# Decoder layer with paged latent attention, gated delta rule and feed-forward

A Trainium2 kernel in Tile, and a series of changes to it. Each change is traced through the code, then its result is given.

The kernel runs one decoder layer on 512 prompt tokens and 8 sample tokens, 520 columns in all, with most products split into a high and a low float32r part. A first loop projects tiles of the input and interleaves two Python generators with its matmuls: latent_heads, and convolve for the previous tile. The main loop then walks 128 steps n over a paged latent cache that indirect DMAs on the GpSimd queue gather into a ring of raw tiles. At each step it also advances mixers(), a filler generator that runs project_qkv and then interleaves delta_rule with prompt_heads. Tile derives every semaphore from the order in which these generators trace their instructions, so a read must be traced after the write that it needs and before the write that replaces it.

## The inputs

The reference program's inputs, by name, type and shape:

~~~text
x_prompt: float32 [1, 512, 1024]
x_sample: float32 [8, 1, 1024]
cache_ckv: float32 [1, 320, 128, 256]
cache_krope: float32 [1, 320, 128, 32]
state_gdn: float32 [1, 8, 8, 64, 64]
state_conv: float32 [1, 8, 3, 1536]
page_table: int32 [8, 32]
p_prompt: float32 [1, 1, 512, 256]
p_sample: float32 [1, 8, 1, 256]
g_attn: float32 [1, 1024]
w_in: float32 [1, 1024, 2736]
w_conv: float32 [1, 4, 1536]
gdn_a_log: float32 [1, 8]
gdn_dt_bias: float32 [1, 8]
g_gdn_out: float32 [1, 64]
g_q_a: float32 [1, 384]
w_q_b: float32 [1, 384, 768]
g_q_nope: float32 [1, 64]
g_q_rope: float32 [1, 32]
g_kv_a: float32 [1, 256]
g_k_rope: float32 [1, 32]
w_kv_b: float32 [1, 256, 1024]
g_k_nope: float32 [1, 64]
w_o: float32 [1, 1024, 1024]
g_ffn: float32 [1, 1024]
w_ffn_gate: float32 [1, 1024, 2816]
w_ffn_up: float32 [1, 1024, 2816]
w_ffn_down: float32 [1, 2816, 1024]
g_ple: float32 [1, 1024]
w_ple_gate: float32 [1, 1024, 1024]
w_ple_proj: float32 [1, 256, 1024]
~~~

## The kernel

This version passes the check below. Parts that the changes do not touch are left out, as marked.

~~~python
import numpy as np
from contextlib import ExitStack
import concourse.bass as bass
import concourse.tile as tile
from concourse import mybir
F32 = mybir.dt.float32
F32R = mybir.dt.float32r
I32 = mybir.dt.int32
AF = mybir.ActivationFunctionType
ALU = mybir.AluOpType
AX = mybir.AxisListType
PSUM = bass.MemoryType.PSUM
DRAM = bass.MemoryType.DRAM
P = 128
TC = dict(schedule_with_timeline_sim=True)
D = 1024
SEQ = 512
NB = 8
NT = SEQ + NB
HN = NT // 2
H = 8
DFF = 2816
CONV = 1536
EPS = 1e-6
SCALE = 96 ** -0.5
NEG = -1.0e30
NTL = 33
C_ID, C_MI, C_MS, C_CM = 0, 128, 192, 256
C_COS, C_SIN, C_TRI, C_BLK = 384, 464, 544, 672
C_SEL, C_Z, C_PM, C_MB, C_BO, C_BD, C_PAD, C_S2 = 800, 808, 936, 937, 945, 1073, 1077, 1078
C_W = C_S2 + 512
# ... lines 32 to 59 left out
def kern(tc, I, O, dbg=None, stop=99):
# ... lines 61 to 63 left out
    def pool(name, bufs=1, space=None, side=None):
        kw = dict(name=name, bufs=bufs)
        if side is not None:
            kw["side"] = side
        if space is not None:
            kw["space"] = space
        return tc.tile_pool(**kw)
    def debug(name, ap):
        if dbg is not None:
            dbg(name, ap)
    def f(t):
        return t.bitcast(F32)
    def bc(ap, n):
        ap = ap.unsqueeze(ap.ndim)
        return ap.to_broadcast(list(ap.shape[:-1]) + [n])
# ... lines 79 to 94 left out
    def load_w(wp, src, k, n, name, bufs_raw=3, tag="w", bufs=2):
        raw = wp.tile([P, k, n], F32, tag=tag + "raw", name=name + "_r", bufs=bufs_raw)
        nc.sync.dma_start(raw, src.rearrange("(k p) n -> p k n", p=P))
        return split_w(wp, raw, k, n, name, tag, bufs)
    def split_w(wp, raw, k, n, name, tag="w", bufs=2):
        hi = wp.tile([P, k, n], F32R, tag=tag + "hi", name=name + "_h", bufs=bufs)
        lo = wp.tile([P, k, n], F32R, tag=tag + "lo", name=name + "_l", bufs=bufs)
        sc.activation(hi, raw, AF.Copy)
        gp.tensor_tensor(out=lo, in0=raw, in1=f(hi), op=ALU.subtract)
        return hi, lo
    dram = ctx.enter_context(pool("dram", 1, DRAM))
# ... lines 106 to 111 left out
    def mm2(name):
        return ps_mm.tile([P, 2, 512], F32, tag="mm", name=name)
    def psc(name):
        return ps_c.tile([P, 512], F32, tag="psc", name=name)
    def pss(name):
        return ps_s.tile([P, 512], F32, tag="pss", name=name)
    def psf(q, name):
        return ps_f[q].tile([P, 512], F32, tag=f"psf{q}", name=name)
    pdc = ExitStack()
    dcp = pdc.enter_context(pool("dcp"))
    pst = ExitStack()
    stp = pst.enter_context(pool("stp", side="right"))
    kq = stp.tile([P, 2, 4, NT], F32, name="kq")
    oTm = stp.tile([P, 4, NT], F32, name="oTm")
# ... lines 126 to 128 left out
    k_nat = midp.tile([P, 4, 512], F32, name="k_nat")
    v_nat = midp.tile([P, 4, 512], F32, name="v_nat")
    ss_k = midp.tile([P, 4, 8], F32, name="ss_k")
    ss_q = midp.tile([P, 4, 8], F32, name="ss_q")
    ctail = midp.tile([P, 12, 11], F32, name="ctail")
    ysm = midp.tile([P, 12, 8], F32, name="ysm")
    px = ExitStack()
    xp = px.enter_context(pool("xp", side="right"))
    xh = xp.tile([P, 8, NT], F32R, name="xh")
    xl = xp.tile([P, 8, NT], F32R, name="xl")
    rb = xp.tile([P, NT], F32, name="rb")
    rin = xp.tile([P, 5], F32, name="rin")
    wkh = dcp.tile([P, 2, 2, 264], F32R, name="wkh")
    wkl = dcp.tile([P, 2, 2, 264], F32R, name="wkl")
    qah = dcp.tile([P, 2, 2, 8, 4], F32R, name="qah")
    qal = dcp.tile([P, 2, 2, 8, 4], F32R, name="qal")
    bd = dcp.tile([P, 8, 4, 8], F32, name="bd")
    s_new = dcp.tile([P, 8], F32, name="s_new")
    cnew = dcp.tile([NB, 256], F32, name="cnew")
    ab = dcp.tile([P, 5, 16], F32, name="ab")
    idx = dcp.tile([P, 64], I32, name="idx")
    xT_d = dram.tile([P, 8, NT], F32, name="xT_d")
    zs_d = dram.tile([P, 4, NT], F32, name="zs_d")
    q_d = dram.tile([P, 4, 8, 96], F32, name="q_d")
    k_d = dram.tile([P, 4, 8, 96], F32, name="k_d")
    v_d = dram.tile([P, 4, 8, 2, 64], F32, name="v_d")
# ... lines 155 to 157 left out
    natB = m0.tile([P, 5, 304], F32, name="natB")
    natA = m0.tile([P, 5, 384], F32, name="natA")
# ... lines 160 to 164 left out
    warm = keep.tile([P, 1], F32, name="warm")
    gp.memset(warm, 0.0)
    sc.activation(warm, warm, AF.Copy)
    cst = keep.tile([P, C_S2], F32, name="cst")
# ... lines 169 to 171 left out
    def load_x(t):
        xn.append(xq.tile([P, D], F32, tag="xn", name=f"xn{t}", bufs=5))
        src = I["x_prompt"][0, t * P:(t + 1) * P, :] if t < 4 else I["x_sample"].rearrange("b o d -> (b o) d")
        nc.sync.dma_start(xn[t] if t < 4 else xn[t][:NB], src)
    R_GF, R_GP, R_GQ, R_GO, R_WC = 0, 8, 16, 19, 20
    NR = R_WC + 48
    rows = nj.tile([NR, P], F32, name="rows")
    ga8 = nj.tile([8, P], F32, name="ga8")
    ga = keep.tile([P, 8], F32, name="ga")
# ... lines 181 to 187 left out
    for lab, n_ in (("B", 304), ("A", 384)):
        wAB[lab] = (nw.tile([P, 8, n_], F32R, name=f"w{lab}_h"), nw.tile([P, 8, n_], F32R, name=f"w{lab}_l"))
    def load_nat(lab, q):
        hi, lo = wAB[lab]
        n_ = hi.shape[-1]
        raw = nx.tile([P, 4, n_], F32, tag="wraw", name=f"w{lab}{q}_r", bufs=2)
        ks = slice(q * 4 * P, (q + 1) * 4 * P)
        if lab == "B":
            nc.sync.dma_start(raw[:, :, 0:288], w_in[ks, 2448:2736].rearrange("(k p) n -> p k n", p=P))
            nc.sync.dma_start(raw[:, :, 288:304], w_in[ks, CONV:CONV + 16].rearrange("(k p) n -> p k n", p=P))
        else:
            nc.sync.dma_start(raw, w_in[ks, 2064:2448].rearrange("(k p) n -> p k n", p=P))
        k4 = slice(q * 4, q * 4 + 4)
        sc.activation(hi[:, k4], raw, AF.Copy)
        gp.tensor_tensor(out=lo[:, k4], in0=raw, in1=f(hi)[:, k4], op=ALU.subtract)
    load_nat("B", 0)
    load_x(1)
# ... lines 205 to 215 left out
    cols = keep.tile([P, NR], F32, name="cols")
# ... lines 217 to 220 left out
    def wtap(i, j):
        return cols[:, R_WC + 12 * j + i:R_WC + 12 * j + i + 1]
    nc.sync.dma_start(cst[:, P:C_S2], I["cst"][:, P:C_S2])
    V_Q, V_KN, V_KR, V_KV, V_AL, V_DT = 0, 96, 160, 192, 448, 456
    vecs = keep.tile([P, 464], F32, name="vecs")
# ... lines 226 to 230 left out
    st = m0.tile([P, 3, 5], F32, name="st")
    st0 = m0.tile([P, 3, 5], F32, name="st0")
    st1 = m0.tile([P, 3, 5], F32, name="st1")
    rst = m0.tile([P, 3, 5], F32, name="rst")
    ve.memset(st, 1.0)
    ssx = m0.tile([P, 5], F32, name="ssx")
    r0 = m0.tile([P, 5], F32, name="r0")
    r1 = m0.tile([P, 5], F32, name="r1")
    ve.memset(ssx, 1.0)
    for t in range(5):
# ... lines 241 to 246 left out
        xg = nx.tile([P, 8, P], F32, tag="xg", name=f"xg{t}", bufs=1)[:, :, :m]
# ... lines 248 to 250 left out
        xr = nx.tile([P, 8, P], F32, tag="junk", name=f"xr{t}", bufs=2)[:, :, :m]
        ve.tensor_copy(xr, p3)
        nc.sync.dma_start(xT_d[:, :, ts_], xr)
    for lab in ("B", "A"):
        for t in range(5) if lab == "A" else ():
            m = P if t < 4 else NB
            junk = nj.tile([P, D], F32, tag="junk2", name=f"junk{t}", bufs=1)
# ... lines 258 to 261 left out
        for t in range(5):
# ... lines 263 to 270 left out
            for q, c0, c1 in parts:
                junk = nj.tile([P, 384], F32, tag="jk", name=f"jk{lab}{t}{q}", bufs=1)
                sc.activation(junk[:m, :c1 - c0], nat[:m, t, c0:c1], AF.Square, accum_out=st[:m, q, t:t + 1])
    prb = mm2("ps_rb")
    for t in range(5):
        n = P if t < 4 else NB
        dg = m0.tile([P, P], F32, tag="dg", name=f"dg{t}", bufs=1)
# ... lines 278 to 284 left out
    ptT = m0.tile([4, 64], I32, name="ptT")
    ptf = m0.tile([4, 64], F32, name="ptf")
# ... lines 287 to 292 left out
    wkT = mb.tile([P, 4, 256], F32, name="wkT")
    qs = mb.tile([NB, 8, 96], F32, name="qs")
    ks = mb.tile([NB, 8, 96], F32, name="ks")
    krn = mb.tile([P, 5, 32], F32, name="krn")
    def to_T(mp, src, K, name, g=None):
        hi = mp.tile([P, K, NT], F32R, name=name + "h")
        lo = mp.tile([P, K, NT], F32R, name=name + "l")
        def split(i_, k, sl):
            if g is None:
                sc.activation(hi[:, k, sl], i_, AF.Copy)
                ve.tensor_tensor(out=lo[:, k, sl], in0=i_, in1=f(hi)[:, k, sl], op=ALU.subtract)
            else:
                gk = cols[:, g + k:g + k + 1]
                sc.activation(hi[:, k, sl], i_, AF.Copy, scale=gk)
                ve.scalar_tensor_tensor(out=lo[:, k, sl], in0=i_, scalar=gk, in1=f(hi)[:, k, sl],
                                        op0=ALU.mult, op1=ALU.subtract)
# ... lines 309 to 321 left out
    def rope(mp, dst, src, t0, n, h, name, m=P):
        cc, ss = (cst[:m, c + 16 * t0:c + 16 * (t0 + n)].rearrange("p (t c) -> p t c", t=n).unsqueeze(2)
                  .to_broadcast([m, n, h, 16]) for c in (C_COS, C_SIN))
        ta, tb, td = (mp.tile([P, 4 * h, 16], F32, tag=f"rope{q}", name=f"{name}{q}", bufs=1)[:m, :n * h]
                      .rearrange("p (t h) c -> p t h c", t=n) for q in range(3))
        x1, x2 = src[:, :, :, 0:16], src[:, :, :, 16:32]
        ve.tensor_tensor(out=ta, in0=x1, in1=cc, op=ALU.mult)
        ve.tensor_tensor(out=tb, in0=x2, in1=ss, op=ALU.mult)
        ve.tensor_tensor(out=td, in0=x1, in1=ss, op=ALU.mult)
        ve.tensor_tensor(out=dst[:, :, :, 0:16], in0=ta, in1=tb, op=ALU.subtract)
        ve.tensor_tensor(out=ta, in0=x2, in1=cc, op=ALU.mult)
        ve.tensor_tensor(out=dst[:, :, :, 16:32], in0=td, in1=ta, op=ALU.add)
    def latent_norm(parts):
        for q, n_ in parts:
            for _ in range(2):
                ve.tensor_tensor(out=st[:, q, :], in0=st[:, q, :], in1=rin, op=ALU.mult)
            rsqrt(rst[:, q, :], st[:, q, :], 1.0 / n_, st0[:, q, :], st1[:, q, :])
            ve.tensor_tensor(out=rst[:, q, :], in0=rst[:, q, :], in1=rin, op=ALU.mult)
    def latent_heads():
# ... lines 341 to 362 left out
        wkc = mk.tile([P, 2, 512], F32, name="wkc")
        wv = mk.tile([P, 2, 512], F32, name="wv")
# ... lines 365 to 370 left out
        wvh, wvl = split_w(mk, wv, 2, 512, "wv", tag="wvs", bufs=1)
        cT = yield from to_T(mk, natB[:, :, 0:256], 2, "cT")
        for j2 in range(2):
            pq = psf(j2, f"ps_wkT{j2}")
# ... lines 375 to 380 left out
        rq = [mb.tile([P, 5, 8], F32, name=f"rq{q}") for q in range(4)]
# ... lines 382 to 384 left out
        for t in range(5):
# ... lines 386 to 395 left out
            kn = mk.tile([P, 8, 96], F32, tag="kn", name=f"kn{t}", bufs=4) if t < 4 else ks
            k3 = ps[:m].rearrange("p (h c) -> p h c", h=8)
            sq = mk.tile([P, 8, 64], F32, tag="sqk", name=f"sqk{t}", bufs=1)
# ... lines 399 to 401 left out
            if t < 4:
# ... lines 403 to 408 left out
                vs = mk.tile([P, 8, 2, 64], F32R, tag="vs", name=f"vs{t}", bufs=1)
# ... lines 410 to 426 left out
        def samples_q():
            st_ = [mq.tile([NB, 768], F32, tag="sq_", name=f"sq_{q}", bufs=1) for q in range(4)]
# ... lines 429 to 437 left out
            qgT = mq.tile([P, 4, 8], F32, name="qgT")
            ve.tensor_copy(qgT, pq[:, :32].rearrange("p (j b) -> p j b", j=4))
            yield
            qabs = mq.tile([P, 2, 2, 8, 4], F32, name="qabs")
# ... lines 442 to 461 left out
            qrT = mq.tile([P, 8, 8], F32, name="qrT")
# ... lines 463 to 471 left out
        for t in range(5):
            m = P if t < 4 else NB
            ve.tensor_scalar(out=natA[:m, t, :], in0=natA[:m, t, :], scalar1=rst[:m, 2, t:t + 1], scalar2=None,
                             op0=ALU.mult)
        qT = yield from to_T(mq, natA, 3, "qaT", R_GQ)
        for hf in range(2):
            w = load_w(mq, I["w_q_b"][0][:, hf * 384:(hf + 1) * 384], 3, 384, f"wqb{hf}", bufs_raw=1, tag="wq", bufs=1)
            qn = mq.tile([P, 4, 4, 96], F32, tag="qn", name=f"qn{hf}", bufs=2)
            qsh = qs[:, hf * 4:(hf + 1) * 4]
            for t in range(5):
# ... lines 482 to 489 left out
                sq = mq.tile([P, 4, 96], F32, tag="sqq", name=f"sqq{hf}{t}", bufs=1)
                sc.activation(sq[:m], q3, AF.Square)
                sc.activation(qn[:, t] if t < 4 else qsh, q3, AF.Copy)
                yield
                ve.tensor_reduce(out=rq[0][:m, t, 0:4], in_=sq[:m, :, 0:64], axis=AX.X, op=ALU.add)
                ve.tensor_reduce(out=rq[0][:m, t, 4:8], in_=sq[:m, :, 64:96], axis=AX.X, op=ALU.add)
            ve.tensor_scalar(out=rq[0][:, :, 4:8], in0=rq[0][:, :, 4:8], scalar1=2.0, scalar2=None, op0=ALU.mult)
            rsqrt(rq[1], rq[0], 1.0 / 64, rq[2], rq[3])
            yield
            for t in (4, 0, 1, 2, 3):
                m = P if t < 4 else NB
                x = qn[:, t] if t < 4 else qsh
                ve.tensor_tensor(out=x[:, :, 0:64], in0=x[:, :, 0:64], in1=bc(rq[1][:m, t, 0:4], 64), op=ALU.mult)
                ve.tensor_tensor(out=x[:, :, 64:96], in0=x[:, :, 64:96], in1=bc(rq[1][:m, t, 4:8], 32), op=ALU.mult)
                gp.tensor_tensor(out=x, in0=x, in1=vecs[:m, V_Q:V_Q + 96].unsqueeze(1).to_broadcast([m, 4, 96]),
                                 op=ALU.mult)
                yield
                if t == 4:
                    rope(mq, qsh[:, :, 64:96].unsqueeze(1), qsh[:, :, 64:96].unsqueeze(1), 4, 1, 4, f"rqs{hf}", NB)
                    if hf:
                        yield from samples_q()
            rope(mq, qn[:, :, :, 64:96], qn[:, :, :, 64:96], 0, 4, 4, f"rq{hf}")
            nc.sync.dma_start(q_d[:, :, hf * 4:(hf + 1) * 4, :], qn)
            yield
        pq_.close()
    pd_ = ExitStack()
    NRAW, NKR = 11, 12
    ckv_rows = I["cache_ckv"].rearrange("o n (r t) c -> (o n r) (t c)", t=4)
    kr_rows = I["cache_krope"].rearrange("o n (r t) c -> (o n r) (t c)", t=4)
    raws, krs, dpool = {}, {}, []
    released = [0]
    def gathers():
        while len(raws) < min(NB * 8, NRAW + released[0]):
            G = len(raws)
            raws[G] = dpool[1].tile([P, 4, 256], F32, tag="raw", name=f"raw{G}", bufs=NRAW)
            krs[G] = dpool[1].tile([P, P], F32, tag="kr", name=f"kr{G}", bufs=NKR)
            off = bass.IndirectOffsetOnAxis(ap=idx[:, G:G + 1], axis=0)
            with tc.high_priority(1500):
                gp.indirect_dma_start(out=raws[G].rearrange("p t c -> p (t c)"), out_offset=None, in_=ckv_rows,
                                      in_offset=off)
                gp.indirect_dma_start(out=krs[G], out_offset=None, in_=kr_rows, in_offset=off)
    def after_heads():
        pm0.close()
        for q in range(2):
            dpool.append(pd_.enter_context(pool(f"d{q}")))
        dpool.append(pd_.enter_context(pool("d2", 2)))
        gathers()
    wk = px.enter_context(pool("wk", 2, side="right"))
    cv = px.enter_context(pool("cv", 2, side="right"))
    def load_win(i):
        c0 = i * P if i < 12 else CONV + 16 + (i - 12) * P
        return [load_w(wk, w_in[q * 512:(q + 1) * 512, c0:c0 + P], 4, P, f"win{i}{q}", bufs_raw=2, bufs=3) for q in range(2)]
    def project_qkv(tiles):
        conv = iter(())
        for i in tiles:
            w = load_win(i)
            ct = cv.tile([P, NT], F32, tag="ct", name=f"ct{i}")
            for hf in range(2):
                ps = psf(hf, f"ps_in{i}{hf}")
                for q in range(2):
                    for k in range(4):
                        for a, b in ((0, 0), (0, 1), (1, 0)):
                            te.matmul(ps[:, :HN], w[q][a][:, k, :], (xh, xl)[b][:, q * 4 + k, hf * HN:(hf + 1) * HN],
                                      start=q + k + a + b == 0, stop=q + k == 4 and a == 1)
                    if q:
                        sl = slice(hf * HN, (hf + 1) * HN)
                        ve.tensor_tensor(out=ct[:, sl], in0=ps[:, :HN], in1=rb[:, sl], op=ALU.mult)
                    next(conv, None)
                    yield
            for _ in conv:
                pass
            conv = convolve(i, ct, psf(0, f"ps_n{i}"))
        for _ in conv:
            yield
    def convolve(i, ct, pn):
        sc.activation(ctail[:, i, :], ct[:, NT - 11:NT], AF.Copy)
        y = cv.tile([P, SEQ], F32, tag="y", name=f"y{i}")
        sc.activation(y, ct[:, :SEQ], AF.Copy, scale=wtap(i, 3))
        for j in (2, 1, 0):
            s = 3 - j
            ve.scalar_tensor_tensor(out=y[:, s:], in0=ct[:, :SEQ - s], scalar=wtap(i, j), in1=y[:, s:],
                                    op0=ALU.mult, op1=ALU.add)
            if j == 1:
                yield
        th = cv.tile([P, NT], F32, tag="th", name=f"th{i}")[:, :SEQ]
        sc.activation(th, y, AF.Tanh)
        yield
        dst = kq[:, 1 - i // 4, i % 4, :SEQ] if i < 8 else y
        ve.scalar_tensor_tensor(out=dst, in0=th, scalar=1.0, in1=y, op0=ALU.add, op1=ALU.mult)
        for t in range(4):
            te.transpose(pn[:, t * P:(t + 1) * P], dst[:, t * P:(t + 1) * P], ident)
        pn4 = pn.rearrange("p (t c) -> p t c", t=4)
        j = i % 4
        if i >= 4:
            sc.activation((k_nat if i < 8 else v_nat)[:, :, j * P:(j + 1) * P], pn4, AF.Copy)
        if i < 8:
            sq = cv.tile([P, NT], F32, tag="th", name=f"sqn{i}")[:, :SEQ]
            sc.activation(sq, pn, AF.Square)
            yield
            ve.tensor_reduce(out=(ss_k if i >= 4 else ss_q)[:, :, 2 * j:2 * j + 2],
                             in_=sq.rearrange("p (t h c) -> p t h c", t=4, h=2), axis=AX.X, op=ALU.add)
        yield
    side = latent_heads()
    conv = iter(())
    for i in (4, 12, 5, 13, 6, 14, 7, 15):
        w = load_win(i)
        ps = mm2(f"ps_in{i}")
        for k in range(8):
            for a, b in ((0, 0), (0, 1), (1, 0)):
                for hf in range(2):
                    te.matmul(ps[:, hf, :HN], w[k // 4][a][:, k % 4, :], (xh, xl)[b][:, k, hf * HN:(hf + 1) * HN],
                              start=k == 0 and a + b == 0, stop=k == 7 and a == 1)
            next(side, None)
            next(conv, None)
        ct = cv.tile([P, NT], F32, tag="ct", name=f"ct{i}")
        ve.tensor_tensor(out=ct.rearrange("p (a n) -> p a n", a=2), in0=ps[:, :, :HN], in1=rb2, op=ALU.mult)
        if i < 12:
            conv = convolve(i, ct, psc(f"ps_n{i}"))
            continue
        th = cv.tile([P, NT], F32, tag="th", name=f"thz{i}")
        sc.activation(th, ct, AF.Tanh, scale=0.5)
        ve.scalar_tensor_tensor(out=th, in0=th, scalar=1.0, in1=ct, op0=ALU.add, op1=ALU.mult)
        nc.sync.dma_start(zs_d[:, i - 12, :], th)
    for _ in side:
        pass
    after_heads()
    d0 = dpool[0]
    pw = d0.tile([P, NTL, 32], F32, name="pw")
    ls = d0.tile([P, 4, 32], F32, name="ls")
    olT = d0.tile([P, 2, 8, NB], F32, name="olT")
    gp.memset(pw, 0.0)
    gp.memset(ls, 0.0)
    def prompt_heads():
        mh = mhp[0]
        for h in range(8):
            vv = mh.tile([P, 4, P], F32R, tag="vv", name=f"vv{h}")
            nc.sync.dma_start(f(vv), v_d[:, :, h].rearrange("p t a c -> p t (a c)"))
            parts = []
            for src, lab in ((q_d, "q"), (k_d, "k")):
                nat = mh.tile([P, 4, 96], F32, tag=lab + "n", name=f"{lab}n{h}", bufs=1)
                nc.sync.dma_start(nat, src[:, :, h, :])
                pk = psf(0, f"ps_{lab}T{h}")
                for t in range(4):
                    te.transpose(pk[:96, t * P:(t + 1) * P], nat[:, t, :], ident)
                hi = mh.tile([96, SEQ], F32R, tag=lab + "h", name=f"{lab}Th{h}", bufs=1)
                lo = mh.tile([96, SEQ], F32R, tag=lab + "l", name=f"{lab}Tl{h}", bufs=1)
                sc.activation(hi, pk[:96, :], AF.Copy)
                ve.tensor_tensor(out=lo, in0=pk[:96, :], in1=f(hi), op=ALU.subtract)
                parts.append((hi, lo))
                yield
            Q, K = parts
            off = (0, 512, 896, 1152)
            pth = mh.tile([P, 1280], F32R, tag="pth", name=f"pth{h}", bufs=1)
            ptl = mh.tile([P, 1280], F32R, tag="ptl", name=f"ptl{h}", bufs=1)
            for i in range(4):
                n_ = (i + 1) * P
                qs = slice(i * P, n_)
                s_ = psf(0, f"ps_sc{h}{i}")[:, :n_]
                te.matmul(s_, Q[0][:, qs], K[0][:, :n_], start=True, stop=False)
                te.matmul(s_, Q[0][:, qs], K[1][:, :n_], start=False, stop=False)
                te.matmul(s_, Q[1][:, qs], K[0][:, :n_], start=False, stop=True)
                ve.tensor_tensor(out=s_[:, qs], in0=s_[:, qs], in1=cst[:, C_CM:C_CM + P], op=ALU.add)
                mx = mh.tile([P, 3], F32, tag="mx", name=f"mx{h}{i}", bufs=4)
                ve.tensor_reduce(out=mx[:, 0:1], in_=s_, axis=AX.X, op=ALU.max)
                ve.tensor_scalar(out=mx[:, 0:1], in0=mx[:, 0:1], scalar1=-SCALE, scalar2=None, op0=ALU.mult)
                pe_ = mh.tile([P, SEQ], F32, tag="pe", name=f"pe{h}{i}")
                sc.activation(pe_[:, :n_], s_, AF.Exp, bias=mx[:, 0:1], scale=SCALE, accum_out=mx[:, 1:2])
                yield
                ve.reciprocal(mx[:, 2:3], mx[:, 1:2])
                sc.activation(pe_[:, :n_], pe_[:, :n_], AF.Copy, scale=mx[:, 2:3])
                pt = psf(0, f"ps_pT{h}{i}")
                for j in range(i + 1):
                    te.transpose(pt[:, j * P:(j + 1) * P], pe_[:, j * P:(j + 1) * P], ident)
                for j in range(i + 1):
                    o = slice(off[j] + (i - j) * P, off[j] + (i - j + 1) * P)
                    sc.activation(pth[:, o], pt[:, j * P:(j + 1) * P], AF.Copy)
                    ve.tensor_tensor(out=ptl[:, o], in0=pt[:, j * P:(j + 1) * P], in1=f(pth)[:, o], op=ALU.subtract)
                yield
            acc = psf(0, f"ps_o{h}")
            for j in range(4):
                w_ = SEQ - j * P
                for n2, b in enumerate((pth, ptl)):
                    te.matmul(acc[:, j * P:], vv[:, j, :], b[:, off[j]:off[j] + w_], start=j == 0 and n2 == 0,
                              stop=j == 3 and n2 == 1)
            e = (h % 2) * 64
            o_ = oTm[e:e + 64, h // 2, 0:SEQ]
            sc.activation(o_, acc[64:128, :], AF.Copy)
            ve.tensor_tensor(out=o_, in0=acc[0:64, :], in1=o_, op=ALU.add)
            yield
        if stop == 2:
            debug("oTm", oTm[:, :, 0:512])
    fac_d = dram.tile([48, SEQ], F32, name="fac_d")
    A_d = dram.tile([2, 64, 32, 32], F32, name="A_d")
    T_d = dram.tile([2, 64, 32, 32], F32, name="T_d")
    X_d = dram.tile([64, 32, 32], F32, name="X_d")
    ys_d = dram.tile([NB, 8, 3, 64], F32, name="ys_d")
    gb_d = dram.tile([NB, 8, 2], F32, name="gb_d")
    os_d = dram.tile([NB, 512], F32, name="os_d")
    rn_d = dram.tile([8, NT], F32, name="rn_d")
    def delta_rule():
        pg = ExitStack()
        g0 = pg.enter_context(pool("g0", side="right"))
        qkT = g0.tile([P, 4, 8, 64], F32, name="qkT")
        u12 = g0.tile([P, 4, 8, 32], F32, name="u12")
        egl = g0.tile([P, 4, 8], F32, name="egl")
        c2 = g0.tile([8, 512], F32, name="c2")
# ... lines 696 to 698 left out
        hist = gc_.tile([P, 12, 24], F32, name="hist")
        for q in range(3):
            scn = gc_.tile([24, 512], F32, tag="scn", name=f"scn{q}")
# ... lines 702 to 708 left out
        yh = gc_.tile([P, 12, 8], F32, tag="yh", name="yh")
        yt = gc_.tile([P, 12, 8], F32, tag="yt", name="yt")
# ... lines 711 to 717 left out
        for q in range(3):
# ... lines 719 to 721 left out
            ctn = gc_.tile([11, 512], F32, tag="scn", name=f"ctn{q}")
# ... lines 723 to 731 left out
        def g5(name):
            return g1.tile([P, 5, 8], F32, name=name)
        xa, ax, tt, s1, s2, pp, gg, be = (g5(n) for n in ("xa", "ax", "tt", "s1", "s2", "pp", "gg", "be"))
        ve.tensor_tensor(out=xa, in0=ab[:, :, 0:8], in1=vecs[:, V_DT:V_DT + 8].unsqueeze(1).to_broadcast([P, 5, 8]), op=ALU.add)
        ve.tensor_scalar(out=ax, in0=xa, scalar1=-1.0, scalar2=None, op0=ALU.mult)
        ve.tensor_tensor(out=ax, in0=ax, in1=xa, op=ALU.max)
        sc.activation(tt, ax, AF.Exp, scale=-1.0)
        ve.tensor_scalar(out=s1, in0=tt, scalar1=2.0, scalar2=None, op0=ALU.add)
# ... lines 740 to 745 left out
        ve.scalar_tensor_tensor(out=pp, in0=pp, scalar=1.0, in1=s1, op0=ALU.add, op1=ALU.mult)
        ve.tensor_scalar(out=xa, in0=xa, scalar1=0.0, scalar2=None, op0=ALU.max)
        ve.scalar_tensor_tensor(out=gg, in0=pp, scalar=2.0, in1=xa, op0=ALU.mult, op1=ALU.add)
        ea = g1.tile([P, 8], F32, name="ea")
# ... lines 750 to 755 left out
        gcl = g1.tile([P, 2, 4, 8], F32, name="gcl")
# ... lines 757 to 763 left out
        rkq, n0, n1 = (g1.tile([P, 2, 4, 8], F32, name=n) for n in ("rkq", "rkq0", "rkq1"))
        sskq = g1.tile([P, 2, 4, 8], F32, name="sskq")
# ... lines 766 to 769 left out
        fac = g1.tile([P, 4, 6, 8], F32, name="fac")
        eg = g1.tile([P, 4, 8], F32, name="eg")
        kd = g1.tile([P, 4, 8], F32, name="kd")
# ... lines 773 to 779 left out
        ve.tensor_tensor(out=kd, in0=gl, in1=gc, op=ALU.subtract)
        ve.tensor_scalar(out=kd, in0=kd, scalar1=0.0, scalar2=None, op0=ALU.min)
        sc.activation(kd, kd, AF.Exp)
        ve.tensor_tensor(out=kd, in0=kd, in1=rk, op=ALU.mult)
# ... lines 784 to 787 left out
        facT = g1.tile([48, SEQ], F32, tag="ysn", name="facT")
# ... lines 789 to 805 left out
        for t in range(4):
            db = g2.tile([P, 3, 8, 64], F32, tag="db", name=f"db{t}")
# ... lines 808 to 811 left out
            dd = g2.tile([P, 8, 64], F32, tag="dd", name=f"dd{t}")
            ve.tensor_tensor(out=dd, in0=db[:, 0], in1=bc(gc[:, t, :], 64), op=ALU.subtract)
            ve.tensor_scalar(out=dd, in0=dd, scalar1=0.0, scalar2=None, op0=ALU.min)
            sc.activation(dd, dd, AF.Exp)
            ve.tensor_tensor(out=dd, in0=dd, in1=bc(rk[:, t, :], 64), op=ALU.mult)
            ea_ = g2.tile([P, 8, 64], F32, tag="ea_", name=f"ea{t}")
            eq_ = g2.tile([P, 8, 64], F32, tag="eq_", name=f"eq{t}")
# ... lines 819 to 823 left out
            at = g2.tile([P, 8, 64], F32, tag="at", name=f"at{t}")
# ... lines 825 to 844 left out
        for j in range(4):
            bk = g2.tile([P, 3, 8, 64], F32, tag="db", name=f"bk{j}").rearrange("p a h c -> p a (h c)")[:, 0:2]
# ... lines 847 to 852 left out
        ysn = g1.tile([NB, 3, 8, 64], F32, name="ysn_s")
        sj = [g2.tile([P, 8, 64], F32, tag=q, name="sj" + q)[:NB] for q in ("dd", "ea_")]
        sn, sn0, sn1, srn = (g1.tile([NB, 2, 8], F32, name=n) for n in ("sn", "sn0", "sn1", "srn"))
# ... lines 856 to 870 left out
        gbn = g1.tile([NB, 8, 2], F32, name="gbn")
# ... lines 872 to 874 left out
        sqk = g0.tile([P, 2, 64], F32, name="sqk")
        sv = g0.tile([P, 32], F32, name="sv")
        sgb = g0.tile([P, 2], F32, name="sgb")
# ... lines 878 to 887 left out
        St = g3.tile([P, 64, 32], F32, name="St")
# ... lines 889 to 894 left out
        big = g3.tile([P, 64, 32], F32, name="big")
        sk = g3.tile([P, 32], F32, name="sk")
# ... lines 897 to 918 left out
        osn = g3.tile([NB, 512], F32, name="osn")
# ... lines 920 to 928 left out
        at_p = gi.tile([P, 32, 32], F32, name="at_p")
        tt_p = gi.tile([P, 32, 32], F32, name="tt_p")
# ... lines 931 to 934 left out
        for j in range(31):
            m, w_ = j + 1, 31 - j
            tmp = gi.tile([P, 256], F32, tag="tmp", name=f"inv{j}", bufs=1)
# ... lines 938 to 943 left out
        tt_x = gi.tile([64, 32, 32], F32, name="tt_x")
# ... lines 945 to 953 left out
        tts = gs.tile([P, 4, 8, 64], F32, name="tts")
        xt = gb.tile([P, 4, 8, 32], F32, name="xt")
        yT = gb.tile([P, 4, 8, 32], F32, name="yT")
# ... lines 957 to 992 left out
        S = gr.tile([P, 4, P], F32, name="S")
        gp.memset(S, 0.0)
        for n in range(8):
# ... lines 996 to 998 left out
            if n:
# ... lines 1000 to 1002 left out
                r_ = gr.tile([P, 512], F32, tag="r", name=f"r{n}")
# ... lines 1004 to 1011 left out
            vn = gr.tile([P, 512], F32, tag="vn", name=f"vn{n}")
# ... lines 1013 to 1047 left out
        for j in range(4):
            sq = g4.tile([P, NT], F32, tag="sqo", name=f"sqo{j}")
# ... lines 1050 to 1054 left out
        no, no0, no1, rno = (g4.tile([P, 5, 8], F32, name=n) for n in ("no", "no0", "no1", "rno"))
# ... lines 1056 to 1059 left out
        rnT = g4.tile([8, NT], F32, name="rnT")
# ... lines 1061 to 1068 left out
        go_ = g4.tile([P, 1], F32, name="go_")
        ve.tensor_scalar(out=go_, in0=cols[:, R_GO:R_GO + 1], scalar1=0.5, scalar2=None, op0=ALU.mult)
        for j in range(4):
            yield
            rbo = g4.tile([P, NT], F32, tag="rbo", name=f"rbo{j}")
# ... lines 1074 to 1076 left out
            zs = g4.tile([P, NT], F32, tag="zs", name=f"zs{j}")
# ... lines 1078 to 1084 left out
    xT = [None] * 8
    hT = [oTg[:, k, :] for k in range(4)] + [oTm[:, k, :] for k in range(4)]
    tail_t = {}
    def v2(ap):
        return ap.rearrange("p (a n) -> p a n", a=2)
    def proj(name, w, K, mov, ps=None, by_half=False):
        ps = ps or mm2(name)
        o = [ps[hf][:, :HN] for hf in range(2)] if isinstance(ps, list) else [ps[:, hf, :HN] for hf in range(2)]
        for g in ((0,), (1,)) if by_half else ((0, 1),):
            for k in range(K):
                for a, b in ((0, 0), (0, 1), (1, 0)):
                    for hf in g:
                        te.matmul(o[hf], w[a][:, k, :], mov[b][:, k, hf * HN:(hf + 1) * HN],
                                  start=k == 0 and (a, b) == (0, 0), stop=k == K - 1 and a == 1)
        return ps
    def split_mixers():
        ew = pew.enter_context(pool("ew", 2, side="right"))
        eo = po_.enter_context(pool("eo", side="right"))
        wv = eo.tile([P, 2, 512], F32, name="wv2")
# ... lines 1104 to 1107 left out
        ah = eo.tile([P, 8, NT], F32R, name="ah")
        al = eo.tile([P, 8, NT], F32R, name="al")
# ... lines 1110 to 1115 left out
    def project_delta():
        ew, ah, al = (tail_t[q] for q in ("ew", "ah", "al"))
        eo = tail_t["eo"]
        for i in range(8):
# ... lines 1120 to 1126 left out
            xr = eo.tile([P, NT], F32, tag="xr", name=f"xres{i}", bufs=2)
# ... lines 1128 to 1130 left out
            yield
    d2 = dpool[2]
    dr = pd_.enter_context(pool("dr", 2))
    def rotary(b, srp):
        for g0_, n_ in ((0, 3), (3, 3), (6, 2)):
            pr_ = pss(f"ps_kr{b}{g0_}")
            for g in range(n_):
                te.transpose(pr_[:, g * P:(g + 1) * P], krs[b * 8 + g0_ + g], ident)
            krT = dr.tile([P, 3 * P], F32, tag="krT", name=f"krT{b}{g0_}", bufs=1)
            sc.activation(krT[:, :n_ * P], pr_[:, :n_ * P], AF.Copy)
# ... lines 1141 to 1147 left out
    def key_norms(b, q, S_, ssq):
        t8 = slice(q * 8, q * 8 + 8)
        rs, r0, r1 = (dr.tile([P, 8, 8], F32, tag=f"rs{a}", name=f"rs{b}{q}{a}") for a in range(3))
        rsqrt(rs, ssq[:, t8], 1.0 / 64, r0, r1, ve if q == 3 else gp)
        (ve if q == 3 else gp).tensor_tensor(out=S_[:, t8], in0=S_[:, t8], in1=rs, op=ALU.mult)
    def softmax_pv(b, S_, srp):
        ve.tensor_tensor(out=S_[:, 0:32], in0=S_[:, 0:32], in1=srp, op=ALU.add)
        ve.tensor_scalar(out=S_[:, 32, :], in0=s_new, scalar1=cst[:, C_MB + b:C_MB + b + 1], scalar2=None, op0=ALU.add)
        m8 = dr.tile([P, 8], F32, tag="m8", name=f"m8{b}")
        ve.tensor_reduce(out=m8, in_=S_.rearrange("p t h -> p h t"), axis=AX.X, op=ALU.max)
        yield
        pm = pss(f"ps_m{b}")
        te.transpose(pm[:8, :P], m8, ident)
        mx = dr.tile([8, 1], F32, tag="mx8", name=f"mx{b}")
        ve.tensor_reduce(out=mx, in_=pm[:8, :P], axis=AX.X, op=ALU.max)
        d8 = dr.tile([8, 8], F32, tag="d8", name=f"d8{b}")
        ve.tensor_scalar(out=d8, in0=ident[:8, :8], scalar1=mx, scalar2=None, op0=ALU.mult)
# ... lines 1165 to 1173 left out
        for i in range(NTL):
            c = i % 4
            o = acc[32 * c:32 * c + 32, 0:256]
            if i < 32:
                te.matmul(o, pw[:, i, :], raws[b * 8 + i // 4][:, i % 4, :], start=i < 4, stop=0 < i - 28 < 4,
                          tile_position=(0, 32 * c))
            else:
                te.matmul(o, pw[:8, 32, :], cnew, start=False, stop=True, tile_position=(0, 0))
            if i % 8 == 7:
                released[0] = b * 8 + i // 4 + 1
                yield
        asb = dr.tile([P, 256], F32, tag="asb", name=f"asb{b}", bufs=1)
# ... lines 1186 to 1189 left out
        rl = dr.tile([P, 1], F32, tag="rl", name=f"rl{b}")
        ve.tensor_tensor(out=rl, in0=po[:, 0:1], in1=cst[:, C_PAD:C_PAD + 1], op=ALU.add)
        ve.reciprocal(rl, rl)
        sl = dr.tile([P, 8], F32, tag="sl", name=f"sl{b}")
        ve.tensor_scalar(out=sl, in0=cst[:, C_SEL:C_SEL + 8], scalar1=rl, scalar2=None, op0=ALU.mult)
        yield
        for k in range(2):
            te.matmul(po[:, 8 + k * 8:16 + k * 8], asb[:, k * P:(k + 1) * P], sl, start=True, stop=True)
        ve.tensor_copy(olT[:, :, :, b], po[:, 8:24].rearrange("p (k h) -> p k h", k=2))
        yield
    def latents_T(n):
        raw = raws[n // 2]
        pt = psc(f"ps_cT{n}")
        for s in range(2):
            for k in range(2):
                te.transpose(pt[:, (s * 2 + k) * P:(s * 2 + k + 1) * P],
                             raw[:, (n % 2) * 2 + s, k * P:(k + 1) * P], ident)
        hi = d2.tile([P, 4, P], F32R, tag="cth", name=f"cth{n}")
        lo = d2.tile([P, 4, P], F32R, tag="ctl", name=f"ctl{n}")
        p4 = pt.rearrange("p (a c) -> p a c", a=4)
        sc.activation(hi, p4, AF.Copy)
        ve.tensor_tensor(out=lo, in0=p4, in1=f(hi), op=ALU.subtract)
        return hi, lo
    pmh = ExitStack()
    mhp = []
    def mixers():
        yield from project_qkv((0, 1, 2, 3, 8, 9, 10, 11))
        px.close()
        mhp.append(pmh.enter_context(pool("mh", 2, side="right")))
        two = [[delta_rule(), 0.6, 0.0], [prompt_heads(), 0.4, 0.0]]
        while two:
            for g in list(two):
                g[2] += g[1]
                while g[2] >= 1.0:
                    g[2] -= 1.0
                    if next(g[0], two) is two:
                        two.remove(g)
                        break
            yield
        pmh.close()
        mid.close()
        yield from split_mixers()
    filler = mixers() if stop != 4 else iter(())
    soft = iter(())
    pace = 0.0
    cur = None
    for n in range(NB * 16):
        b, i0 = n // 16, (n % 16) * 2
        if i0 == 0:
            c0 = 0 if b % 2 == 0 else 4
            q0 = 0 if b % 2 == 0 else 260
            qo = 0 if b % 2 == 0 else 256
# ... lines 1242 to 1244 left out
            ssq = d2.tile([P, 32, 8], F32, tag="ssq", name=f"ssq{b}")
            S_ = d2.tile([P, NTL, 8], F32, tag="S_", name=f"S{b}")
            srp = d2.tile([P, 32, 8], F32, tag="srp", name=f"srp{b}")
        gathers()
        if cur is None:
            cur = latents_T(0)
# ... lines 1251 to 1253 left out
        for s in range(2):
# ... lines 1255 to 1261 left out
            sq = d2.tile([P, 2, 256], F32, tag="sqk", name=f"sqk{b}{i}")
# ... lines 1263 to 1271 left out
            pace += 1.1
            while pace >= 1.0:
                next(filler, None)
                pace -= 1.0
# ... lines 1276 to 1296 left out
    ovs = d0.tile([P, 4, NB], F32, name="ovs")
# ... lines 1298 to 1306 left out
    uh = e0.tile([P, 8, NT], F32R, name="uh")
    ul = e0.tile([P, 8, NT], F32R, name="ul")
    rr, sa = kq[:, 0, 0, :], kq[:, 0, 1, :]
    ex = pt_s.enter_context(pool("ex", 2))
    def norm_input(i, g, hi, lo, first):
        sq = ex.tile([P, NT], F32, tag="sq", name=f"sq{g}{i}")
        if first:
            sc.activation(sa, hT[i], AF.Square)
        else:
            sc.activation(sq, hT[i], AF.Square)
            (ve if i == 7 else gp).tensor_tensor(out=sa, in0=sa, in1=sq, op=ALU.add)
        gk = cols[:, g + i:g + i + 1]
        sc.activation(hi[:, i, :], hT[i], AF.Copy, scale=gk)
        ve.scalar_tensor_tensor(out=lo[:, i, :], in0=hT[i], scalar=gk, in1=f(hi)[:, i, :],
                                op0=ALU.mult, op1=ALU.subtract)
    def norm_scale(name):
        ps = psc("ps_" + name)
        n5, n0, n1 = (ex.tile([P, 5], F32, tag=f"n5{q}", name=f"{name}{q}") for q in range(3))
# ... lines 1325 to 1338 left out
    for i0 in (0, 4):
        w = [load_w(ew, I["w_o"][0][512:1024, (i0 + q) * P:(i0 + q + 2) * P], 4, 2 * P, f"wom{i0 + q}", bufs=3) for q in (0, 2)]
        for hf in range(2):
            sl = slice(hf * HN, (hf + 1) * HN)
            for q in range(2):
                ps = mm2(f"ps_wom{i0}{hf}{q}")
                for t in range(2):
                    for k in range(4):
                        for a, b in ((0, 0), (0, 1), (1, 0)):
                            te.matmul(ps[:, t, :HN], w[q][a][:, k, t * P:(t + 1) * P], (ah, al)[b][:, 4 + k, sl],
                                      start=k == 0 and a + b == 0, stop=k == 3 and a == 1)
                x2 = (oTm if i0 else oTg)[:, 2 * q:2 * q + 2, sl]
                ve.tensor_tensor(out=x2, in0=ps[:, :, :HN], in1=x2, op=ALU.add)
                for t in range(2) if hf else ():
# ... lines 1353 to 1355 left out
    if stop == 5:
        debug("h1", oTg); debug("h1b", oTm)
    norm_scale("nf")
    pf_ = ExitStack()
    ef = pf_.enter_context(pool("ef"))
    fh = ef.tile([P, 22, NT], F32R, name="fh")
    fl = ef.tile([P, 22, NT], F32R, name="fl")
    for i in range(22):
# ... lines 1364 to 1368 left out
        gt = ex.tile([P, NT], F32, tag="gt", name=f"gt{i}")
        th = ex.tile([P, NT], F32, tag="th", name=f"tf{i}")
# ... lines 1371 to 1390 left out
    if stop == 5:
        debug("h2", oTg); debug("h2b", oTm)
    norm_scale("np")
    el = pt_s.enter_context(pool("el"))
    pe2 = el.tile([P, 5, 256], F32, name="pe2")
    nc.sync.dma_start(pe2[:, 0:4, :], I["p_prompt"][0, 0].rearrange("(t p) c -> p t c", p=P))
    nc.sync.dma_start(pe2[:NB, 4, :], I["p_sample"][0, :, 0, :])
    eh = el.tile([P, 2, NT], F32R, name="eh")
    eL = el.tile([P, 2, NT], F32R, name="eL")
# ... lines 1400 to 1409 left out
    for i in range(8):
# ... lines 1411 to 1423 left out
        gt = ex.tile([P, NT], F32, tag="gt", name=f"ggt{i}")
        th = ex.tile([P, NT], F32, tag="th", name=f"gth{i}")
        yo = el.tile([P, 4, P], F32, tag="yo", name=f"yo{i}", bufs=2)
# ... lines 1427 to 1442 left out
        yq = el.tile([NB, P], F32, tag="yq", name=f"yq{i}", bufs=2)
# ... lines 1444 to 1450 left out
_INS = ['x_prompt', 'x_sample', 'cache_ckv', 'cache_krope', 'state_gdn', 'state_conv', 'page_table', 'p_prompt',
# ... lines 1452 to 1454 left out
_OUTS = [('y_prompt', (1, 512, 1024)), ('y_sample', (8, 1, 1024)), ('ckv_prompt', (1, 1, 512, 256)),
# ... lines 1456 to 1458 left out
def kernel(**inputs):
    import concourse.bacc as _bacc
    from concourse.bass_utils import run_bass_kernel_spmd as _run
    nc = _bacc.Bacc("TRN2", target_bir_lowering=False, num_devices=1)
    arrays, ins, outs = {}, {}, {}
    for name in _INS:
        a = np.ascontiguousarray(inputs[name])
        arrays[f"in_{name}_dram"] = a
        ins[name] = nc.dram_tensor(f"in_{name}_dram", a.shape, mybir.dt.from_np(a.dtype), kind="ExternalInput").ap()
    a = constants()
    arrays["in_cst_dram"] = a
    ins["cst"] = nc.dram_tensor("in_cst_dram", a.shape, F32, kind="ExternalInput").ap()
    for i, (name, shape) in enumerate(_OUTS):
        outs[name] = nc.dram_tensor(f"out_{i}_dram", shape, F32, kind="ExternalOutput").ap()
    with tile.TileContext(nc, **TC) as tc:
        kern(tc, ins, outs)
    r = _run(nc, [arrays], core_ids=[0])
    return tuple(r.results[0][f"out_{i}_dram"] for i in range(len(_OUTS)))
~~~

## The check

Each version is built for the chip and then run in the instruction-level simulator with its race detector on. The run must end, and the outputs must be finite and agree with the reference within bounds. A version can fail by a data race (a PSUM bank conflict among them), a semaphore race, a deadlock, NaN or inf, wrong values, a read of memory that it has not written, or a refusal by the build. The simulator fills memory that was never written with NaN and refuses most reads of bytes that still belong to an earlier tile. Tile gives a tile its slot at its first write; tiles of one tag take their slots in the order in which the code first writes them, while other ready work may be reordered; a deadlock over slots is found when the kernel is built.

## Change 1, to the kernel above

~~~diff
--- before.py
+++ after.py
@@ -513,16 +513,23 @@
             yield
         pq_.close()
     pd_ = ExitStack()
-    NRAW, NKR = 11, 12
+    NRAW, NKR = 11, 11
     ckv_rows = I["cache_ckv"].rearrange("o n (r t) c -> (o n r) (t c)", t=4)
     kr_rows = I["cache_krope"].rearrange("o n (r t) c -> (o n r) (t c)", t=4)
     raws, krs, dpool = {}, {}, []
     released = [0]
+    early = 2
+    kr_early = dcp.tile([P, early, P], F32, name="kr_early")
     def gathers():
-        while len(raws) < min(NB * 8, NRAW + released[0]):
+        n = early if not dpool else min(NB * 8, NRAW + max(early, released[0]))
+        while len(raws) < n:
             G = len(raws)
-            raws[G] = dpool[1].tile([P, 4, 256], F32, tag="raw", name=f"raw{G}", bufs=NRAW)
-            krs[G] = dpool[1].tile([P, P], F32, tag="kr", name=f"kr{G}", bufs=NKR)
+            if G < early:
+                raws[G] = oTm.rearrange("p j t -> p (j t)")[:, G * 1024:(G + 1) * 1024].rearrange("p (t c) -> p t c", t=4)
+                krs[G] = kr_early[:, G, :]
+            else:
+                raws[G] = dpool[1].tile([P, 4, 256], F32, tag="raw", name=f"raw{G}", bufs=NRAW)
+                krs[G] = dpool[1].tile([P, P], F32, tag="kr", name=f"kr{G}", bufs=NKR)
             off = bass.IndirectOffsetOnAxis(ap=idx[:, G:G + 1], axis=0)
             with tc.high_priority(1500):
                 gp.indirect_dma_start(out=raws[G].rearrange("p t c -> p (t c)"), out_offset=None, in_=ckv_rows,
~~~

The change makes the first two cache gathers land in two views of oTm and in a new kr_early buffer instead of pool slots, and sets NKR to 11. Two things are to be checked: whether softmax_pv's last reads of raws[0] and raws[1] come before prompt_heads' first write of oTm, and whether gathers() asks for each further raw and kr slot only after its earlier tile's readers are issued.

In `softmax_pv(0)` the matmuls with i 0 to 3 read raws[0] and those with i 4 to 7 read raws[1]; only then does `if i % 8 == 7:` first set `released[0]`, to 2. The kernel above makes raws[11], which latents_T(22) reads, only when 11 < 11 + released[0], and the diff does not touch the loop over n that paces softmax_pv. The eight matmuls are thus traced by n = 22. project_qkv takes 8 × 4 yields plus 3 of convolve(11), 35 filler steps. prompt_heads writes oTm on its 11th advance; at 0.4 per pass that is pass 28, step 63. At 2.2 steps per n this falls in n = 28, so the write follows the reads and Tile makes it wait for them.

The limit starts at 11 + 2 = 13: raws[2] to raws[12] and krs[2] to krs[12] fill 11 slots each. Tile G then takes the slot of G − 11, and is created only when G − 11 < released[0]. By then softmax_pv has traced its last read of that raw, and its first line has already consumed `srp`, which rotary derives from krs. Both requests follow their readers.

Verdict: it passes the check.

Result: the version passed the check.

## Change 2, on top of change 1

~~~diff
--- before.py
+++ after.py
@@ -596,9 +596,10 @@
             ve.tensor_reduce(out=(ss_k if i >= 4 else ss_q)[:, :, 2 * j:2 * j + 2],
                              in_=sq.rearrange("p (t h c) -> p t h c", t=4, h=2), axis=AX.X, op=ALU.add)
         yield
+    gathers()
     side = latent_heads()
     conv = iter(())
-    for i in (4, 12, 5, 13, 6, 14, 7, 15):
+    for i in (4,12,5,13,6,14,7,15,0,1,2,3):
         w = load_win(i)
         ps = mm2(f"ps_in{i}")
         for k in range(8):
~~~

The change calls gathers() once before latent_heads() and adds tiles 0 to 3 to the main projection loop, while project_qkv keeps them in its list. Two things are to be checked: whether every convolve result of tiles 0 to 3 is complete in kq, ss_q and ctail before delta_rule reads it, and whether idx is written and oTm is otherwise unused when the early gathers run.

For a tile below 4, convolve has four yields, so five `next(conv, None)` calls end it, and the first loop makes eight per tile. convolve(0), convolve(1) and convolve(2) end during tiles 1, 2 and 3. convolve(3) is only created, because after the loop just `for _ in side:` is drained. project_qkv still lists 0 to 3, ends each generator with `for _ in conv:`, and writes kq[:, 1, i, :SEQ], ctail[:, i, :] and the ss_q columns whole. delta_rule() is created after `yield from project_qkv(...)`, so all twelve tiles are complete before it reads.

The page-table tiles `ptT` and `ptf` stand in straight-line code above the new call, so the index work precedes the generators. With dpool empty, gathers() stops at two gathers, in columns 0 to 2047 of oTm's 2080. The next printed writer of oTm is prompt_heads, after 35 project_qkv steps and 28 passes: step 63, n = 28. latents_T(26) needs raws[13], which requires released[0] above 2, hence i = 15 passed; raws[0] and raws[1] are read before that write.

Verdict: it passes the check.

Result: the version passed the check.

## Change 3, on top of change 2

~~~diff
--- before.py
+++ after.py
@@ -599,7 +599,7 @@
     gathers()
     side = latent_heads()
     conv = iter(())
-    for i in (4,12,5,13,6,14,7,15,0,1,2,3):
+    for i in (4,12,5,13,6,14,7,15,0,1):
         w = load_win(i)
         ps = mm2(f"ps_in{i}")
         for k in range(8):
~~~

The change shortens the main projection loop's list to end with tiles 0 and 1, leaving tiles 2 and 3 to project_qkv, which still lists 0 to 3. Two things are to be checked: whether repeating tiles 0 and 1 in project_qkv leaves the same values in kq, ss_q and ctail, and whether a convolve generator left pending at the loop's end holds no result or slot needed later.

convolve(i) stores ctail[:, i, :] with an activation, kq[:, 1, i, :SEQ] with a scalar_tensor_tensor from th and y, and its two ss_q columns with a tensor_reduce. None of the three takes its old contents as an input, so a second pass replaces and never accumulates. project_qkv lists 0 to 3 and drains every generator before `two = [[delta_rule(), 0.6, 0.0], ...`. The values delta_rule finds for all four tiles are those of project_qkv, built from the same w, xh and xl.

convolve(0) receives eight `next(conv, None)` calls during tile 1 and needs five. convolve(1) is created in the last pass and never advanced, so none of its lines is traced. Its argument `psc(f"ps_n{i}")` names a PSUM tile, but a slot is given at the first write, the te.transpose inside the body, so no slot is held. Its y and th are never requested. The ct of tile 1 has one write and no reader, and its slot is free after that write. project_qkv asks for a fresh ct and computes tile 1 in full, so nothing pending is needed.

Verdict: it passes the check.

Result: the version passed the check.

## Change 4, on top of change 1

~~~diff
--- before.py
+++ after.py
@@ -1220,7 +1220,7 @@
     pmh = ExitStack()
     mhp = []
     def mixers():
-        yield from project_qkv((0, 1, 2, 3, 8, 9, 10, 11))
+        yield from project_qkv((2,3,8,9,10,11))
         px.close()
         mhp.append(pmh.enter_context(pool("mh", 2, side="right")))
         two = [[delta_rule(), 0.6, 0.0], [prompt_heads(), 0.4, 0.0]]
~~~

The change removes tiles 0 and 1 from the list that mixers() passes to project_qkv. Two things are to be checked: whether softmax_pv still reads raws[0] and raws[1] before the now earlier prompt_heads writes oTm, and whether the parts of kq, ss_q and ctail that belong to tiles 0 and 1 are written before delta_rule reads them.

Six tiles give project_qkv 24 yields plus 3 of convolve(11), 27 filler steps. prompt_heads writes oTm on its 11th advance, pass 28 of `two`, which is step 55; at 2.2 steps per n that is not before n = 24. In the kernel above, raws[11] for latents_T(22) exists only once `released[0]` is set, at i = 7, after the matmuls on raws[0] and raws[1]. Neither diff touches the loop over n that paces softmax_pv, so these reads still precede the write.

ctail is [P, 12, 11], and index i is written by the first line of convolve(i), `sc.activation(ctail[:, i, :], ct[:, NT - 11:NT], AF.Copy)`. The first loop's list `(4, 12, 5, 13, 6, 14, 7, 15)` creates convolve for 4 to 7, and project_qkv now for 2, 3 and 8 to 11: ten of twelve. ctail[:, 0:2, :], 22 floats per partition, has no writer. delta_rule's `ctn` loop builds three [11, 512] tiles, which by their shape hold 4 tile indices each, so it reaches indices 0 and 1 at q = 0. kq[:, 1, 0:2] and ss_q[:, :, 0:4] also lack writers, but `sskq` stands below `ctn`, so the unwritten ctail is read first.

Verdict: it reads memory that it has not written, or goes out of bounds.

Result: the version read memory that it had not written, or went out of bounds.

~~~text
RuntimeError: Attempt to read data for sbuf tensor ctail_90 (id: 12) accessed memory that's partially uninitialized
~~~

## Change 5, on top of change 2

~~~diff
--- before.py
+++ after.py
@@ -1221,7 +1221,7 @@
     pmh = ExitStack()
     mhp = []
     def mixers():
-        yield from project_qkv((0, 1, 2, 3, 8, 9, 10, 11))
+        yield from project_qkv((8,9,10,11))
         px.close()
         mhp.append(pmh.enter_context(pool("mh", 2, side="right")))
         two = [[delta_rule(), 0.6, 0.0], [prompt_heads(), 0.4, 0.0]]
~~~

The change removes tiles 0 to 3 from project_qkv's list, so that the main projection loop alone handles them. Two things are to be checked: whether the convolve generator of each of tiles 0 to 3 runs to its end, so that kq, ss_q and ctail are fully written, and whether softmax_pv's reads of raws[0] and raws[1] precede the now earlier prompt_heads writes to oTm.

The first loop ends with tile 3, and for `i < 12` its pass closes with `conv = convolve(i, ct, psc(f"ps_n{i}"))` and `continue`. Generators 0, 1 and 2 get eight `next(conv, None)` calls each during the following tile and need five. After tile 3 there is no following tile: the next lines are `for _ in side:` and `after_heads()`, and project_qkv starts from its own local `conv = iter(())`. The body of convolve(3) never starts, so its first line, the activation into ctail[:, 3, :], is never traced. Those 11 floats per partition have no writer now that project_qkv lists only 8 to 11. By its three [11, 512] tiles, delta_rule's `ctn` loop covers 3 × 4 tile indices and reads index 3 at q = 0. kq[:, 1, 3, :SEQ] and ss_q[:, :, 6:8] are also missing, but `sskq` stands below `ctn`.

project_qkv shrinks to 16 + 3 = 19 steps, which moves the first oTm write to step 47, in n = 21. Every byte of that exchange has been written, so a wrong order there would show as wrong values in the final comparison. The read of unwritten ctail precedes it.

Verdict: it reads memory that it has not written, or goes out of bounds.

Result: the version read memory that it had not written, or went out of bounds.

~~~text
RuntimeError: Attempt to read data for sbuf tensor ctail_90 (id: 12) accessed memory that's partially uninitialized
~~~

## Change 6, to the kernel above

~~~diff
--- before.py
+++ after.py
@@ -1213,7 +1213,7 @@
     pmh = ExitStack()
     mhp = []
     def mixers():
-        yield from project_qkv((0, 1, 2, 3, 8, 9, 10, 11))
+        yield from project_qkv((2,3,8,9,10,11))
         px.close()
         mhp.append(pmh.enter_context(pool("mh", 2, side="right")))
         two = [[delta_rule(), 0.6, 0.0], [prompt_heads(), 0.4, 0.0]]
~~~

The change shortens the list given to project_qkv in mixers() to tiles 2, 3 and 8 to 11. Two things are to be checked: whether every tile whose kq, ss_q and ctail entries delta_rule reads is projected and convolved somewhere, and whether the pools opened after the now earlier px.close() take over memory only after the last reads of xh, xl and the wk and cv tiles.

convolve(i) opens with `sc.activation(ctail[:, i, :], ct[:, NT - 11:NT], AF.Copy)`, the write of index i in the [P, 12, 11] ctail. The first loop runs `(4, 12, 5, 13, 6, 14, 7, 15)`; tiles 12 to 15 take the zs_d path, so it creates convolve for 4 to 7. project_qkv now adds 2, 3 and 8 to 11. Ten indices are written; 0 and 1 are projected nowhere. delta_rule's `ctn` loop, `for q in range(3):` with [11, 512] tiles, covers 3 × 4 indices and reads ctail[:, 0:2, :] at q = 0, 22 floats per partition that nobody wrote. kq[:, 1, 0:2] and ss_q[:, :, 0:4] are equally unwritten, but `sskq` stands below `ctn`, so ctail is met first.

`px.close()` follows `yield from project_qkv`, whose last act is to drain convolve(11) in `for _ in conv:`. All reads of xh, xl and the wk and cv tiles are traced by then, and Tile releases a tile only after all its accessors. The pools mh and g0 take that memory in order; the failure is the ctail read.

Verdict: it reads memory that it has not written, or goes out of bounds.

Result: the version read memory that it had not written, or went out of bounds.

~~~text
RuntimeError: Attempt to read data for sbuf tensor ctail_90 (id: 12) accessed memory that's partially uninitialized
~~~
